# A change to a kernel

A Trainium2 kernel in raw Bass. Each change is traced through the code before it is run; then its result is given, and at the end why.

## The inputs

From the reference program:

~~~python
D_MODEL = 1024
BATCH = 1
SEQ = 256
DEPTH = 1
CHUNK = 64
D_MIX = D_MODEL
N_GROUPS = 4
GROUP_W = D_MIX // N_GROUPS
HEAD_DIM = 64
FOX_HEADS = GROUP_W // HEAD_DIM
FOX_DH = HEAD_DIM
Q_BLOCK = 128
FOX_BIAS_INIT = 2.0
GDN_HEADS = GROUP_W // HEAD_DIM
GDN_DK = HEAD_DIM
GDN_DV = HEAD_DIM
GDN_CONV = 4
HG_HEADS = GROUP_W // HEAD_DIM
HG_DK = HEAD_DIM
HG_DV = HEAD_DIM
HG_KW = HG_HEADS * HG_DK
GLA_HEADS = GROUP_W // HEAD_DIM
GLA_DV = HEAD_DIM
GLA_DK = HEAD_DIM // 2
GLA_KW = GLA_HEADS * GLA_DK
GLA_RANK = 16
GLA_NORM = 16.0
LA_BLOCK = 16
D_FF = ((8 * D_MODEL // 3 + 255) // 256) * 256
FFN_CONV = 3
EPS = 1e-6
IN_SIZES = (
    3 * GROUP_W, FOX_HEADS,
    3 * GROUP_W, GDN_HEADS, GDN_HEADS, GROUP_W,
    HG_KW, HG_KW, GROUP_W, GROUP_W,
    2 * GLA_KW, GROUP_W, GLA_RANK, GROUP_W,
)
IN_COLS = sum(IN_SIZES)
A_HEADS = 8
A_HEAD_DIM = 64
A_WIDTH = A_HEADS * A_HEAD_DIM
MOBA_BLOCK = 256
MOBA_TOPK = 3
MOBA_Q_CHUNK = 32
B_HEADS = 8
B_NOPE = 64
B_ROPE = 32
def setup_inputs(seed=0):
    out = dict(first_inputs(seed))
    for name, value in second_inputs(seed + 1).items():
        if name != "x":
            out[name + "_2"] = value
    return out
def setup_inputs(seed=0):
    import zlib
    import numpy as np
    out = dict(_drawn_inputs(seed))
    spreads = {}
    factors = {'fox_b_f': 19.006,
     'gla_b_gk': 4.737,
     'ffn_conv_b': 4.253,
     'mix_norm_g_2': 8.0,
     'q_norm_g_2': 8.0,
     'kv_norm_g_2': 8.0,
     'ffn_norm_g_2': 43.766,
     'final_norm_g_2': 7.497}
    for name, (base, spread) in spreads.items():
        noise = np.random.default_rng([zlib.crc32(name.encode()), seed]).standard_normal(out[name].shape)
        drawn = base * np.exp(spread * noise) if base else spread * noise
        out[name] = jnp.asarray(drawn.astype(out[name].dtype))
    for name, factor in factors.items():
        out[name] = (out[name] * factor).astype(out[name].dtype)
    return out
~~~

## The kernel

This version passes the check below. Parts that the changes do not touch are left out, as marked.

~~~python
import itertools
import math
import numpy as np
import concourse.bass as bass
from concourse import mybir
F32 = mybir.dt.float32
F16 = mybir.dt.float16
I32 = mybir.dt.int32
U32 = mybir.dt.uint32
ALU = mybir.AluOpType
ACT = mybir.ActivationFunctionType
AX = mybir.AxisListType
S = 256
D = 1024
EPS = 1e-6
BIG = 1e30
TWO_PI = 2.0 * math.pi
PI_A = 6.28125
PI_B = 0.00193500518798828125
PI_C = TWO_PI - PI_A - PI_B
# ... lines 21 to 35 stand in the diff
LA_LEAST = -60000.0
ACT_UP = 4.0
# ... lines 38 to 67 left out
        parts.append(np.ascontiguousarray(a, dtype=np.float32))
# ... lines 69 to 136 left out
    def take(self, pe, *use, hold=False, counted=True, evictions=1):
        b = self.order.pop(0)
        if not hold:
            self.order.append(b)
        if self.uses[b]:
            pe.wait_ge(self.emptied[b], self.uses[b])
        self.uses[b] += evictions
        self.fills[b] += counted
        self.of[use] = (b, self.uses[b], self.fills[b])
        return self.tiles[b]
    def give(self, *use):
        self.order.append(self.of[use][0])
    def tile(self, *use):
        return self.tiles[self.of[use][0]]
    def fill(self, *use):
        return self.filled[self.of[use][0]]
    def empty(self, *use):
        return self.emptied[self.of[use][0]]
    def full(self, *use):
        b, _, n = self.of[use]
        return self.filled[b], n
    def free(self, *use):
        b, n, _ = self.of[use]
        return self.emptied[b], n
    def left(self, *use):
        b, n, _ = self.of[use]
        return self.emptied[b], n - 1
class Arena:
    def __init__(self, tensor, at, end):
        self.t, self.at, self.end = tensor, at, end
    def take(self, *shape):
        n = int(np.prod(shape))
        assert self.at + n <= self.end, (self.at, n, self.end)
        ap = self.t[:, self.at:self.at + n]
        self.at += n
        if len(shape) == 2:
            return ap.rearrange("p (a b) -> p a b", a=shape[0])
        if len(shape) == 3:
            return ap.rearrange("p (a b c) -> p a b c", a=shape[0], b=shape[1])
        return ap
class Memory:
    pass
def memory(nc):
# ... lines 180 to 184 left out
    m.rows = sbuf("rows", NROWS)
    m.X = sbuf("X", 2 * D)[:, :].rearrange("p (t n) -> p t n", t=2)
    m.HT = sbuf("HT", 2 * D)[:, :].rearrange("p (c n) -> p c n", c=8)
    m.MIX = m.HT.rearrange("p c n -> p (c n)").rearrange("p (t n) -> p t n", t=2)
    m.ring = sbuf("ring", NSLOTS * SLOT)
    m.small = small = sbuf("small", 1024)
    m.positions = sbuf("positions", 2)[:, :]
    END = 33920
# ... lines 193 to 201 left out
    m.ss = [tempo.take(4) for _ in range(4)]
    m.gdn_rstd = tempo.take(2, 8)
    m.beta, m.g, m.sp, m.xa = (tempo.take(2, 4) for _ in range(4))
# ... lines 205 to 215 left out
    m.fin = K(m, "half")[:, 12:16]
    m.xs = [whole(0), whole(10240), whole(22528), whole(14336)]
# ... lines 218 to 233 left out
        for _ in range(2):
# ... lines 235 to 250 left out
    squared = a.at
# ... lines 252 to 267 left out
        at = lent.at
        m.Kl[n] = []
        for _ in range(2):
# ... lines 271 to 284 left out
    m.ang, m.kk, m.posf = a.take(2, 48), a.take(2, 48), a.take(2)
# ... lines 286 to 323 left out
    def f16(ap, *shape):
# ... lines 325 to 327 left out
        if len(shape) == 3:
            return ap.rearrange("p (a b c) -> p a b c", a=shape[0], b=shape[1])
        if len(shape) == 4:
            return ap.rearrange("p (a b c d) -> p a b c d", a=shape[0], b=shape[1], c=shape[2])
# ... lines 332 to 338 stand in the diff
    late = [a.take(512), small[:, 0:512]]
    m.late = [x_.rearrange("p (j n) -> p j n", j=2) for x_ in late]
    m.Wh, m.Wl = ([f16(x_[:, 256 * k:256 * (k + 1)], 2, 256) for k in range(2)]
                  for x_ in (t[:, 32768:33280], small[:, 512:1024]))
    m.slots16 = f16(small[:, 512:1024], 4, 256)
    m.iota2 = f16(m.cst[:, 128:256], 128, 2)
    x_ = m.X.rearrange("p t n -> p (t n)")
    ht = m.HT.rearrange("p c n -> p (c n)")
    m.halves_h, m.halves_l = ([f16(b_[:, 1024 * i:1024 * (i + 1)]) for b_ in (x_, spare, ht)] for i in range(2))
# ... lines 348 to 354 stand in the diff
    m.top = [a.take(16, 16) for _ in range(2)]
    m.idx = [a.take(16, 16) for _ in range(2)]
# ... lines 357 to 363 left out
    m.numbers = a.take(256).bitcast(F16).rearrange("p (s h n) -> p s h n", s=2, h=8)
    m.starts = f16(a.take(16), 16, 2)
# ... lines 366 to 374 stand in the diff
    return m.cst[:, a:a + n]
def C(m, name, i=0, n=1):
    a, _ = COL_AT[name]
# ... lines 378 to 382 left out
    at = FIRST_AT[name]
# ... lines 384 to 392 left out
def two(ap):
    return ap.rearrange("p (h n) -> p h n", h=2)
# ... lines 395 to 402 left out
class Loads:
    def __init__(self, d, ring, s):
        self.ring, self.s = ring, s
        self.src, self.at = [], {}
# ... lines 407 to 426 left out
        for q in range(64):
            self.u[q] = len(self.src)
            self.src.append(d["expert_u"][q])
# ... lines 430 to 442 stand in the diff
    pass
def by_turns(*gens):
# ... lines 445 to 454 left out
    for _ in by_turns(*gens):
# ... lines 456 to 460 left out
    for i, _ in enumerate(first):
# ... lines 462 to 467 left out
    for n, _ in enumerate(gdn):
        for _ in range(2 if n < 18 else 1):
            next(side, None)
    for _ in side:
# ... lines 472 to 476 left out
        for _ in range({"behind": 1, "front": 0, "between": 1 + last}[place]):
            for attention in steps:
                next(attention, None)
        for _ in range(n):
            next(filler)
        for _ in range({"behind": 0, "front": 2, "between": 1 - last}[place]):
# ... lines 483 to 485 left out
    for _ in range(3):
        next(conv)
    for _ in range(4):
        next(first)
    run(conv)
UN = 1.0 / (W_UP * X_UP)
UN_Y = 1.0 / (W_UP * ACT_UP)
SPLIT_OF = {"w_up": 0, "w_down": 22, "w_in2": 33, "w_a": 49, "w_b": 51, "w_out2": 53, "w_query": 57}
def tensor_program(k):
    pe, s, m, ps, ld = k.nc.tensor, k.s, k.m, k.ps, k.ld
    ident, ones = K(m, "ident"), K(m, "ones")
    HT = m.HT
# ... lines 498 to 500 left out
    def norm_tile(n, t):
        for q in range(2):
            b = ps.take(pe, "norm", n, t, q)
            pe.wait_ge(s["norm_half_a" if q == 0 else "norm_half_b"], 2 * n + t + 1)
            for i in range(4):
                c = 4 * q + i
                tr = pe.transpose(b[:, i * 128:(i + 1) * 128], m.xs[n][:, t, c * 128:(c + 1) * 128], ident)
            tr.then_inc(ps.fill("norm", n, t, q), 1)
    def normed(n):
# ... lines 510 to 523 stand in the diff
        for g, t in order:
            w = widths[g]
            b = ps.take(pe, name, g, t)
            ts_ = slice(t * 128, (t + 1) * 128)
            for c in range(chunks):
# ... lines 529 to 531 left out
                mov = [x_.rearrange("p (c n) -> p c n", n=w)[:, c % 4, :] for x_ in k.split_buffer(j, 4 * w)]
                mm = three(b[:, 0:w], [x_[:, c, ts_] for x_ in hT], mov, c == 0, c == chunks - 1)
            mm.then_inc(ps.fill(name, g, t), 1)
            yield
    def project_pieces(name, hT, widths, first, chunks=8, buffer=k.split_buffer, split=s["split_lo"]):
        n = chunks // 4
        for g, w in enumerate(widths):
            for half in range(n):
                j = first + n * g + half
                mov = [x_.rearrange("p (c n) -> p c n", n=w) for x_ in buffer(j, 4 * w)]
                for t in range(2):
# ... lines 543 to 548 left out
                    if half == n - 1:
                        mm.then_inc(ps.fill(name, g, t), 1)
# ... lines 551 to 578 left out
    def turn(use, srcs, rows=128, evictions=1):
        b = ps.take(pe, *use, evictions=evictions)
        for i, src in enumerate(srcs):
            tr = pe.transpose(b[0:rows, i * 128:(i + 1) * 128], src, ident)
# ... lines 583 to 588 left out
    def attention(p, n_heads, rows, vN, base, lag=1):
# ... lines 590 to 668 left out
        for n, (src, at) in enumerate(((m.kn, 1), (m.kb, 1), (m.qn, 2), (m.qi, 2))):
# ... lines 670 to 864 left out
        for n, src in enumerate((P1(m, "fox_q"), P1(m, "fox_k"))):
# ... lines 866 to 947 left out
        for n, src in enumerate((m.P2[:, :, 0:512], m.P2[:, :, 512:1024])):
# ... lines 949 to 957 left out
        for n, _ in enumerate(heads_done):
# ... lines 959 to 986 left out
        for n, src in enumerate((m.QN, m.KF)):
# ... lines 988 to 1003 left out
        for n, _ in enumerate(pieces):
# ... lines 1005 to 1018 left out
    for _ in range(2):
# ... lines 1020 to 1023 left out
    for _ in range(4):
# ... lines 1025 to 1027 left out
    fill = filler()
# ... lines 1029 to 1035 left out
    for _ in range(3):
# ... lines 1037 to 1052 left out
    for t in range(2):
        for q4 in range(4):
            b = ps.take(pe, "sub", t, q4)
            if (t, q4) == (0, 0):
                pe.wait_ge(*ld.landed(ld.at["sub"]))
# ... lines 1058 to 1063 left out
            mm.then_inc(ps.fill("sub", t, q4), 1)
    def expert_in_whole(q):
        w = ld.slot(ld.u[q]).rearrange("p (j c n) -> p j c n", j=2, c=8)
        b = ps.take(pe, "u", q)
# ... lines 1068 to 1074 stand in the diff
        w_h, w_l = (x_[kk].rearrange("p (j c n) -> p j c n", j=2, c=8) for x_ in (m.halves_h, m.halves_l))
        b = ps.take(pe, "u", q)
        between = gates(GATES_IN[q]) if q in GATES_IN else iter(())
# ... lines 1078 to 1085 stand in the diff
    def slots(t):
        b = ps.take(pe, "slots", t)
        pe.wait_ge(s["slots_named"], t + 1)
        pe.transpose(b[:, 0:128], m.selidx[t][:, 0, :], ident)
        pe.transpose(b[:, 128:256], m.selidx[t][:, 1, :], ident)
        pe.transpose(b[:, 256:384], m.slot_gate[t].rearrange("p h k -> p (h k)"),
                     ident).then_inc(ps.fill("slots", t), 1)
    def gates(g):
        oh1, oh2 = m.oh1[g % 2], m.oh2[g % 2]
        for hf in range(2):
# ... lines 1096 to 1098 left out
            for i in range(4):
                for part in range(2):
# ... lines 1101 to 1103 left out
                    if (i, part) == (3, 1):
                        mm.then_inc(ps.fill("G", g, hf), 1)
                    yield
    for q in range(64):
        if q < WHOLE:
            expert_in_whole(q)
        else:
            expert_in(q)
# ... lines 1112 to 1137 stand in the diff
    steps, variances = [0], [0]
    def step(ins):
# ... lines 1140 to 1142 left out
    def after(n):
        nv.wait_ge(s["vector_step"], n)
# ... lines 1145 to 1147 left out
    def variance(name, ap, scale):
        nv.tensor_scalar(ap, ap, scale, EPS, ALU.mult, ALU.add).then_inc(s["variance"], 1)
        variances[0] += 1
        k.power[name] = variances[0]
    def evict(use, dst, src, scale=None):
        nv.wait_ge(*ps.full(*use))
        if scale is None:
            nv.tensor_copy(dst, src).then_inc(ps.empty(*use), 1)
        else:
            nv.tensor_scalar(dst, src, scale, None, ALU.mult).then_inc(ps.empty(*use), 1)
    def norm_var(n, t):
        ss = m.ss[n][:, 2 * t:2 * t + 1]
# ... lines 1160 to 1163 left out
    def norm_scaled(n, t):
        nv.wait_ge(s["rstd"], k.power["norm", n, t])
        if n == 0:
            nv.wait_ge(s[f"x{t}_landed"], 16)
        nv.tensor_scalar(m.xs[n][:, t, 512:1024], m.X[:, t, 512:1024], m.ss[n][:, 2 * t:2 * t + 1], None,
                         ALU.mult).then_inc(s["norm_half_b"], 1)
    def norm_turned(n, t):
# ... lines 1171 to 1175 left out
        ins.then_inc(ps.empty("norm", n, t, 1), 1)
# ... lines 1177 to 1188 left out
        nv.scalar_tensor_tensor(out=lo, in0=ld.slot(i), scalar=W_UP, in1=hi,
                                op0=ALU.mult, op1=ALU.subtract).then_inc(s["split_lo"], 1)
    def head_var(name, src, sq, ss, n_heads, width, mean=True):
# ... lines 1192 to 1196 left out
    def out_norm(p, gain, at, gated, parts=2):
# ... lines 1198 to 1219 left out
        nv.scalar_tensor_tensor(out=dst, in0=x, scalar=-1.0, in1=x, op0=ALU.mult,
                                op1=ALU.min).then_inc(s["soft_in"], 1)
    def log_sigmoid(n, dst, x):
        nv.wait_ge(s["soft_ln"], n)
        return nv.scalar_tensor_tensor(out=dst, in0=x, scalar=0.0, in1=dst, op0=ALU.min, op1=ALU.subtract)
    def attention(p, n_heads, scale, base, lag=1, parts=1):
# ... lines 1226 to 1282 left out
        nv.scalar_tensor_tensor(out=lo, in0=ld.slot(j), scalar=W_UP, in1=hi,
                                op0=ALU.mult, op1=ALU.subtract).then_inc(s["first_lo"], 1)
# ... lines 1285 to 1331 left out
        g, sp, xa, beta = m.g, m.sp, m.xa, m.beta
# ... lines 1333 to 1345 left out
        squared = step(nv.tensor_tensor(m.gdn_sq, m.qkv[:, :, 0:512], m.qkv[:, :, 0:512], ALU.mult))
# ... lines 1347 to 1350 left out
        nv.scalar_tensor_tensor(out=g, in0=sp, scalar=-1.0, in1=m.ea.unsqueeze(1).broadcast_to([128, 2, 4]),
                                op0=ALU.mult, op1=ALU.mult).then_inc(s["gdn_g"], 1)
# ... lines 1353 to 1543 left out
        at = FIRST_AT["fox_q"]
# ... lines 1545 to 1575 left out
    def whole_T(name, dst, at=0, chunks=8):
# ... lines 1577 to 1581 left out
        x_ = m.X[:, t, g * 512:(g + 1) * 512]
        nv.wait_ge(*ps.full(name, g, t))
        nv.scalar_tensor_tensor(out=x_, in0=ps.tile(name, g, t)[:, :], scalar=1.0 if name == "out" else UN_Y, in1=x_,
                                op0=ALU.mult, op1=ALU.add).then_inc(ps.empty(name, g, t), 1)
# ... lines 1586 to 1608 left out
        ang, kk, posf = m.ang, m.kk, m.posf
# ... lines 1610 to 1637 left out
        nv.scalar_tensor_tensor(out=m.al[:, i, :], in0=m.us[i % 4][:, 0, :], scalar=ACT_UP, in1=m.ah[:, i, :],
                                op0=ALU.mult, op1=ALU.subtract).then_inc(s["act_lo"], 1)
# ... lines 1640 to 1643 left out
        for kk in range(2):
# ... lines 1645 to 1665 left out
        for hf in range(2):
# ... lines 1667 to 1687 left out
        at = (slice(None), slice(c0, c0 + 4), slice(t * 128, (t + 1) * 128))
        nv.wait_ge(*ps.left(*use))
        nv.scalar_tensor_tensor(out=lo[at], in0=four(ps.tile(*use)[:, :]), scalar=ACT_UP, in1=hi[at], op0=ALU.mult,
                                op1=ALU.subtract).then_inc(ps.empty(*use), 1)
# ... lines 1692 to 1759 left out
        nv.scalar_tensor_tensor(out=ap, in0=ps.tile(name, g, t)[:, :], scalar=UN_Y, in1=ap, op0=ALU.mult,
                                op1=ALU.mult).then_inc(ps.empty(name, g, t), 1)
# ... lines 1762 to 1805 left out
        ins = nv.tensor_scalar(ckv[:, t, :], ckv[:, t, :], m.rk[:, t, :], None, ALU.mult)
# ... lines 1807 to 1810 left out
    fill = filler()
# ... lines 1812 to 1853 left out
    def choose(t):
        sl, top, idx, best, pos = m.sl[t], m.top[t], m.idx[t], m.best[t], m.pos[t]
        cand = m.cand[:, :, 0:NCAND]
        for h in range(8):
            if h % 2 == 0:
                nv.wait_ge(*ps.free("sub", t, h // 2))
            two = (2 * h, 2 * h + 1)
# ... lines 1861 to 1865 left out
        for h in range(0, 8, 2):
            two = (h, h + 1)
# ... lines 1868 to 1872 left out
    def name_slots(t):
        gate, best, pos = m.slot_gate[t], m.best[t], m.pos[t]
        nv.wait_ge(s["chosen"], t + 1)
        nv.tensor_tensor(gate, best, best[:, :, 0:1].broadcast_to([128, 8, 16]),
                         ALU.subtract).then_inc(s["gate_in"], 1)
# ... lines 1878 to 1900 left out
        shape = [128, 64, 16, 2]
        for i, (places, op) in enumerate(((m.starts, ALU.is_le), (m.iota2[:, 0:16, :], ALU.is_equal))):
# ... lines 1903 to 1912 left out
            c = step(nv.tensor_tensor(eq[:, :, 0:16], eq[:, :, 0:16], eq[:, :, 16:32], ALU.add))
            after(c)
# ... lines 1915 to 1920 stand in the diff
        c = step(nv.reciprocal(m.gsum, m.gsum))
        after(c)
        nv.tensor_tensor(gate, gate, m.gsum.unsqueeze(2).broadcast_to([128, 8, 16]),
                         ALU.mult).then_inc(s["slots_named"], 1)
        yield
    def slots_evicted(t):
        b = ps.tile("slots", t)
        sl_ = slice(t * 128, (t + 1) * 128)
        nv.wait_ge(*ps.full("slots", t))
# ... lines 1930 to 1932 left out
        nv.scalar_tensor_tensor(out=m.slots16[:, 3, sl_], in0=b[:, 256:384], scalar=G_UP, in1=m.slots16[:, 2, sl_],
                                op0=ALU.mult, op1=ALU.subtract).then_inc(ps.empty("slots", t), 1)
# ... lines 1935 to 1937 left out
    def expert_lo(n):
        i, kk = k.expert(n), n % 3
        nv.wait_ge(s["expert_hi"], n + 1)
# ... lines 1941 to 1952 stand in the diff
        nv.tensor_tensor(oh1, numbers, of[0], ALU.is_equal)
        after(c)
        c = step(nv.tensor_tensor(oh2[:, 1], oh2[:, 0], of[3], ALU.mult))
        after(c)
        nv.tensor_tensor(oh2[:, 0], oh2[:, 0], of[2], ALU.mult).then_inc(s["one_hots"], 1)
    def weigh(g):
        n = 2 * k.answered(g)
        nv.wait_ge(*ps.free("u", k.answered(g) - 1))
        for hf in range(2):
            e = m.answers[:, 0:n, 8 * g + 4 * hf:8 * g + 4 * hf + 4]
            nv.wait_ge(*ps.left("G", g, hf))
            nv.scalar_tensor_tensor(out=e, in0=ps.tile("G", g, hf)[:, :].rearrange("p (t j) -> p j t", t=4)[:, 0:n, :],
                                    scalar=1.0 / G_UP, in1=e, op0=ALU.mult,
                                    op1=ALU.mult).then_inc(ps.empty("G", g, hf), 1)
# ... lines 1967 to 1973 stand in the diff
        for hf in range(2):
            nv.wait_ge(*ps.free("G", n // 8 - 1, hf))
# ... lines 1976 to 1982 stand in the diff
    after(c)
    nv.scalar_tensor_tensor(out=m.starts, in0=K(m, "iota")[:, 0:16].unsqueeze(2).broadcast_to([128, 16, 2]),
                            scalar=16.0, in1=rows.unsqueeze(2).broadcast_to([128, 16, 2]), op0=ALU.mult,
                            op1=ALU.min).then_inc(s["iota"], 1)
    for _ in range(8):
# ... lines 1988 to 1990 left out
    for _ in range(2):
        next(chosen)
    expert_lo(1)
    for q in range(WHOLE, 64):
# ... lines 1995 to 1999 left out
        for _ in range(SEARCH.get(q, 0)):
            next(chosen)
        if q - 1 in GATES_IN:
            weigh(GATES_IN[q - 1])
        if q == 63:
            w_lo(0)
            w_lo(1)
# ... lines 2007 to 2050 stand in the diff
    def step(ins):
        ins.then_inc(s["scalar_step"], 1)
        steps[0] += 1
        return steps[0]
    def after(n):
        na.wait_ge(s["scalar_step"], n)
# ... lines 2057 to 2059 left out
    def evict(use, dst, src, scale=None):
        na.wait_ge(*ps.full(*use))
        if scale is None:
            na.copy(dst, src).then_inc(ps.empty(*use), 1)
        else:
            na.activation(dst, src, ACT.Copy, scale=scale).then_inc(ps.empty(*use), 1)
    def norm_square(n, t, *added):
        for hf in range(2):
            na.wait_ge(*added[hf % len(added)])
            hs_ = slice(hf * 512, (hf + 1) * 512)
            ins = na.activation(m.xs[n][:, t, hs_], m.X[:, t, hs_], ACT.Square,
                                accum_out=m.ss[n][:, 2 * t + hf:2 * t + hf + 1])
        ins.then_inc(s["norm_squared"], 1)
    def norm_scaled(n, t):
        na.wait_ge(s["rstd"], k.power["norm", n, t])
        na.activation(m.xs[n][:, t, 0:512], m.X[:, t, 0:512], ACT.Copy,
                      scale=m.ss[n][:, 2 * t:2 * t + 1]).then_inc(s["norm_half_a"], 1)
    def norm_turned(n, t):
        b = ps.tile("norm", n, t, 0)
        na.wait_ge(*ps.full("norm", n, t, 0))
        for i in range(4):
            ins = na.activation(m.HT[:, i, t * 128:(t + 1) * 128], b[:, i * 128:(i + 1) * 128], ACT.Copy,
                                scale=C(m, ("norm1", "norm2", "mix", "ffn")[n], i))
        ins.then_inc(ps.empty("norm", n, t, 0), 1)
# ... lines 2084 to 2091 left out
        hi, _ = k.split_buffer(j, ld.src[i].shape[1])
# ... lines 2093 to 2095 left out
        na.activation(hi, ld.slot(i), ACT.Copy, scale=W_UP).then_inc(s["split_hi"], 1)
# ... lines 2097 to 2100 left out
        na.activation(ap, ap, ACT.Ln, bias=1.0).then_inc(s["soft_ln"], 1)
    def attention(p, n_heads, base, lag=1, parts=1):
        sums, mx, sc = m.sums[p], m.mx[p], m.sc[p]
        sem = "moba" if p == "fox" else p
        def scores(h):
            na.wait_ge(s[sem + "_max"], base + h + 1)
            for i, at in enumerate((slice(0, 128), slice(128, 384))):
                ins = na.activation(sc[h % 3][:, at], sc[h % 3][:, at], ACT.Exp, bias=mx[:, 2 * h + i:2 * h + i + 1],
                                    accum_out=sums[:, 2 * h + i:2 * h + i + 1])
# ... lines 2110 to 2139 left out
        hi, _ = k.first_buffer(i, ld.src[j].shape[1])
# ... lines 2141 to 2145 left out
        na.activation(hi, ld.slot(j), ACT.Copy, scale=W_UP).then_inc(s["first_hi"], 1)
# ... lines 2147 to 2272 left out
        for n, _ in enumerate(decayed("hg", 2)):
# ... lines 2274 to 2330 left out
        for kk in range(2):
# ... lines 2332 to 2388 left out
        at = (slice(None), slice(c0, c0 + 4), slice(t * 128, (t + 1) * 128))
# ... lines 2390 to 2429 left out
    fill = filler()
# ... lines 2431 to 2454 left out
    def expert_hi(n):
        i, kk = k.expert(n), n % 3
        na.wait_ge(*ld.landed(i))
# ... lines 2458 to 2463 left out
        elif n >= 67 - WHOLE:
            na.wait_ge(s["v_done"], n - 66 + WHOLE)
        na.activation(m.halves_h[kk], ld.slot(i), ACT.Copy, scale=W_UP).then_inc(s["expert_hi"], 1)
    def gelu(q):
        n = k.gated(q)
        src = ps.tile("u", q)[:, :].rearrange("p (j n) -> p j n", j=2)
        scale = 1.0 if q < WHOLE else UN
        na.wait_ge(*ps.full("u", q))
        if n:
# ... lines 2473 to 2484 stand in the diff
                          ps.tile("G", g, hf)[:, :].rearrange("p (t j) -> p j t", t=4)[:, n:128, :],
                          ACT.Copy, scale=1.0 / G_UP).then_inc(ps.empty("G", g, hf), 1)
# ... lines 2487 to 2497 stand in the diff
        for t in range(2):
            if q == EXP_AFTER[t]:
                na.wait_ge(s["gate_in"], t + 1)
                na.activation(m.slot_gate[t], m.slot_gate[t], ACT.Exp).then_inc(s["gate_exp"], 1)
        expert_hi(q + 3 - WHOLE)
        if q in GATES_IN:
            keep_gates(GATES_IN[q])
    na.wait_ge(s["late_weighed"], 64 - LATE)
    for q in range(64):
        if q + 2 < 64:
# ... lines 2508 to 2526 stand in the diff
    def phase(n):
        ng.drain().then_inc(s["phase"], 1)
        ng.wait_ge(s["phase"], 4 * n)
    def power(ap, name=None):
# ... lines 2531 to 2534 left out
        ng.tensor_tensor(ap, ap, K(m, "half")[:, 0:n], ALU.pow).then_inc(s["rstd"], 1)
# ... lines 2536 to 2547 left out
        for _ in range(24):
# ... lines 2549 to 2565 left out
        for _ in range(6):
# ... lines 2567 to 2587 left out
        for _ in range(8):
# ... lines 2589 to 2617 left out
        for _ in range(3):
# ... lines 2619 to 2622 left out
        for _ in range(3):
# ... lines 2624 to 2627 left out
        for _ in range(3):
# ... lines 2629 to 2632 left out
        for _ in range(6):
# ... lines 2634 to 2637 left out
    for _ in range(4):
# ... lines 2639 to 2666 left out
    def choose(t):
# ... lines 2668 to 2674 left out
        for h in range(8):
            ng.wait_ge(s["halves_chosen"], 8 * t + h + 1)
            for r0, r1, w, at in ((0, WIDE, 16, 0), (WIDE, 16, 2, 16 * WIDE)):
                n = r1 - r0
                ins = ng.tensor_tensor(m.cand[:, h, at:at + n * w].rearrange("p (a b) -> p a b", a=n),
# ... lines 2680 to 2691 stand in the diff
    read += [(s["first_lo"], i + 1) for i in range(14)]
    read += [(s["out_half"], g + 1) for g in range(2)]
# ... lines 2694 to 2698 left out
    for i, src in enumerate(ld.src):
        if i == ld.at["w_in_n"]:
            sp.dma_start(m.cst[:, 576:NCONST], k.d["consts"][:, 576:NCONST]).then_inc(s["rest_landed"], 16)
            sp.dma_start(m.rows[:, :], k.d["rows"]).then_inc(s["rest_landed"], 16)
        if i == ld.at["sub"]:
            for g in range(2):
                for t in range(2):
                    sp.wait_ge(*ps.free("out2", g, t))
            for t in range(2):
# ... lines 2708 to 2730 stand in the diff
    k.s = Sems(nc)
    k.m = memory(nc)
    k.ps = Banks(nc, k.s)
    k.ld = Loads(d, k.m.ring, k.s)
    k.power = {}
# ... lines 2736 to 2762 left out
    k.kept = nc.dram_tensor("x_kept", (2, 128, D), F32, kind="Internal").ap()
# ... lines 2764 to 2774 left out
    flat, at = [], 0
# ... lines 2776 to 2780 left out
def kernel(**inputs):
# ... lines 2782 to 2788 left out
    at, part = 0, {}
# ... lines 2790 to 2805 left out
    row = np.concatenate([x["fox_on_g"][0], x["gdn_on_g"][0], x["hg_on_g"][0], x["gla_on_g"][0], x["gdn_a_log"][0],
                          x["gdn_dt_bias"][0], x["fox_b_f"][0], x["gla_b_gk"][0]])
    up = x["w_up"][0].reshape(1024, 2, 22, 128).transpose(0, 2, 1, 3).reshape(1024, 5632)
# ... lines 2809 to 2815 stand in the diff
        "cols": cols,
        "rows": np.tile(row[None, :], (128, 1)),
# ... lines 2818 to 2828 left out
        "w_query_t": lay_n(x["w_peer_query_2"][0], [256] * 8, per=8),
        "sub_t": subs.transpose(3, 0, 1, 2).ravel(),
# ... lines 2831 to 2837 stand in the diff
    sent, d = {}, {}
    for name, arr in arrays.items():
        arr = np.ascontiguousarray(arr)
# ... lines 2841 to 2846 left out
~~~

## The check

Each version is built for the chip and then run in the instruction-level simulator with its race detector on. The run must end, and the outputs must be finite and agree with the reference within bounds. A version can fail by a data race, a semaphore race, a deadlock, NaN or inf, wrong values, a read of memory that it has not written, or a refusal by the build. The simulator fills memory that was never written with NaN and refuses most reads of bytes that still belong to an earlier tile. The race detector takes semaphore waits and drains, with what follows from them, as order. Queue order serves between TensorE's matmuls and transposes, except in the row-tile case below; on another engine it does not order a compute instruction's write after an earlier compute instruction's read, whatever the distance. It also counts as data races, when nothing orders them, two engines on one PSUM bank and 32-partition quadrant, reads included; two matmuls from different row tiles of one tiling mode into one bank and quadrant; and two Pool instructions in which different Q7 cores both read or both write the same 16 partitions, the cores being counted from each operand's start partition. A wait on an engine's compute instruction covers its earlier compute instructions. Most reads of SBUF or PSUM bytes last written under another tensor's name are refused, padding included.

## Change 1, to the kernel above

~~~diff
--- before.py
+++ after.py
@@ -21,15 +21,22 @@
 ROUND = 12582912.0
 SLOT = 2048
 NSLOTS = 5
+NG = 32
+NT = S - NG
+NK = 128 // NG
+GROUPS = NT // 8
 WHOLE = 3
 LATE = 26
 SLOTS_AFTER = (10, 24)
 EXP_AFTER = (6, 20)
-GATES_IN = {LATE + 35 * g // 31: g for g in range(32)}
+GATES_IN = {LATE + 35 * g // (GROUPS - 1): g for g in range(GROUPS)}
 SEARCH = {3: 1, 4: 1, 5: 2, 6: 1, 7: 1, 8: 2, 9: 1, 10: 2, 11: 1, 12: 1, 13: 1, 14: 1, 15: 2, 16: 2, 17: 1, 18: 1,
           19: 2, 20: 1, 21: 1, 22: 2}
 WIDE = 5
 NCAND = 16 * WIDE + 2 * (16 - WIDE)
+ROWS_IN = [min(NG, 5 * (q + 1) // 4) for q in range(64)]
+ROWS_OUT = [max(0, min(NG, q - 26)) for q in range(64)]
+ROW_GELU = 26
 OPENINGS = {4: 0, 5: 0, 6: 0, 8: 1, 9: 1, 10: 1, 13: 2, 14: 2, 15: 2, 16: 2}
 W_UP = 64.0
 LA_UP = 16.0
@@ -332,7 +339,7 @@
         return ap
     spare = m.ring[:, 4 * SLOT:5 * SLOT]
     lent = m.ring[:, 3 * SLOT:4 * SLOT]
-    m.answers = t[:, 0:32768].rearrange("p (j n) -> p j n", n=256)
+    m.answers = t[:, 0:128 * NT].rearrange("p (j n) -> p j n", n=NT)
     at0, _ = CONST_AT["causal"]
     a = Arena(m.cst, at0, NCONST)
     m.xh, m.xl = (f16(a.take(1024), 8, 256) for _ in range(2))
@@ -348,7 +355,14 @@
     a = Arena(t, 32768, END)
     m.oh1 = [f16(a.take(512), 4, 128, 2) for _ in range(2)]
     m.oh2 = [f16(lent[:, 1024 * k:1024 * (k + 1)], 2, 4, 128, 2) for k in range(2)]
-    a = Arena(t, 19968, 32768)
+    g = Arena(t, 128 * NT, 32768)
+    m.h_rows = g.take(1024)
+    m.row_sums = m.h_rows
+    m.fetched = [g.take(1024) for _ in range(3)]
+    g = Arena(t, 33792, END)
+    m.row_at = g.take(NG).bitcast(U32)
+    m.row_gate, m.row_dots, m.row_sel = (g.take(NG) for _ in range(3))
+    a = Arena(t, 16384, 128 * NT)
     m.qq = a.take(16, 256)
     m.sl = [a.take(16, 128) for _ in range(2)]
     m.s2 = [a.take(128) for _ in range(2)]
@@ -366,9 +380,11 @@
     m.selidx = [a.take(2, 128) for _ in range(2)]
     m.slot_gate = [a.take(8, 16) for _ in range(2)]
     m.gsum = a.take(8)
+    m.places = a.take(128).bitcast(U32)
     m.eq = [f16(m.qq[:, 8 + 4 * i:12 + 4 * i, :].rearrange("p a n -> p (a n)"), 64, 32) for i in range(2)]
     m.res, m.junk, m.X_back = whole(0), whole(2 * D), whole(4 * D)
     m.final_gain = t[:, 6 * D:7 * D]
+    m.acc_kept = t[:, 8192:8192 + 8 * NT].rearrange("p (c n) -> p c n", c=8)
     return m
 def K(m, name):
     a, n = CONST_AT[name]
@@ -430,13 +446,19 @@
             self.k.append(q % 3)
         for q in range(64):
             self.v[q] = len(self.src)
-            self.src.append(d["expert_v"][q])
+            self.src.append(d["expert_v"][256 * q:256 * (q + 1)].rearrange("(j p) n -> p j n", j=2))
             self.k.append((1, 2, 0, 3)[q % 4])
         self.nth = [self.k[:i + 1].count(k) for i, k in enumerate(self.k)]
         self.before = [max((j for j in range(i) if self.k[j] == k), default=None) for i, k in enumerate(self.k)]
     def slot(self, i):
         k = self.k[i]
-        return self.ring[:, k * SLOT:k * SLOT + self.src[i].shape[1]]
+        n = math.prod(self.src[i].shape[1:])
+        return self.ring[:, k * SLOT:k * SLOT + n]
+    def landing(self, i):
+        src = self.src[i]
+        if len(src.shape) == 2:
+            return self.slot(i)
+        return self.slot(i).rearrange("p (j n) -> p j n", j=src.shape[1])
     def landed(self, i):
         return self.s[f"slot{self.k[i]}_landed"], 16 * self.nth[i]
 class Kernel:
@@ -510,14 +532,14 @@
         for t in range(2):
             for q in range(2):
                 pe.wait_ge(*ps.free("norm", n, t, q))
-    def three(out_, stat, mov, start, stop, between=None):
-        pe.matmul(out_, stat[0], mov[0], start=start, stop=False)
+    def three(out_, stat, mov, start, stop, between=None, shared=False):
+        pe.matmul(out_, stat[0], mov[0], start=start, stop=False, skip_group_check=shared)
         if between:
             next(between, None)
-        pe.matmul(out_, stat[0], mov[1], start=False, stop=False)
+        pe.matmul(out_, stat[0], mov[1], start=False, stop=False, skip_group_check=shared)
         if between:
             next(between, None)
-        return pe.matmul(out_, stat[1], mov[0], start=False, stop=stop)
+        return pe.matmul(out_, stat[1], mov[0], start=False, stop=stop, skip_group_check=shared)
     def by_tiles(g0, groups):
         return [(g, t) for t in range(2) for g in range(g0, g0 + groups)]
     def project_split(name, hT, widths, first, order, chunks=8):
@@ -1068,7 +1090,7 @@
         pe.wait_ge(*ld.landed(ld.u[q]))
         for j in range(2):
             for c in range(8):
-                mm = pe.matmul(b[:, j * 256:(j + 1) * 256], w[:, j, c, :], HT[:, c, :], start=(c == 0), stop=(c == 7))
+                mm = pe.matmul(b[:, j * 256:j * 256 + NT], w[:, j, c, :], HT[:, c, NG:256], start=(c == 0), stop=(c == 7))
         mm.then_inc(ps.fill("u", q), 1)
     def expert_in(q):
         kk = (q - WHOLE) % 3
@@ -1078,8 +1100,8 @@
         pe.wait_ge(s["expert_lo"], q - WHOLE + 1)
         for j in range(2):
             for c in range(8):
-                mm = three(b[:, j * 256:(j + 1) * 256], (w_h[:, j, c, :], w_l[:, j, c, :]),
-                           (m.xh[:, c, :], m.xl[:, c, :]), c == 0, c == 7, between if 8 * j + c >= 4 else None)
+                mm = three(b[:, j * 256:j * 256 + NT], (w_h[:, j, c, :], w_l[:, j, c, :]),
+                           (m.xh[:, c, NG:256], m.xl[:, c, NG:256]), c == 0, c == 7, between if 8 * j + c >= 4 else None)
         mm.then_inc(ps.fill("u", q), 1)
         for _ in between:
             pass
@@ -1112,26 +1134,49 @@
         if q in SLOTS_AFTER:
             slots(SLOTS_AFTER.index(q))
     acc = [ps.take(pe, "acc", i, hold=True, counted=False) for i in range(4)]
-    def expert_out(q, places):
+    def expert_out(q, banks):
         kk = (64 - WHOLE + q) % 3
-        w_h, w_l = (x_[kk].rearrange("p (j n) -> p j n", j=2) for x_ in (m.halves_h, m.halves_l))
-        for j in range(2):
-            for t, hf in places:
-                cs, ts_ = slice(hf * 512, (hf + 1) * 512), slice(t * 128, (t + 1) * 128)
-                mm = three(acc[2 * t + hf][:, :], (m.Wh[q % 2][:, j, ts_], m.Wl[q % 2][:, j, ts_]),
-                           (w_h[:, j, cs], w_l[:, j, cs]), q == 0 and j == 0, q == 63 and j == 1)
+        w_h, w_l = (x_[kk].rearrange("p (j c n) -> p j c n", j=2, c=8) for x_ in (m.halves_h, m.halves_l))
+        for i in banks:
+            for j in range(2):
+                for odd in range(2):
+                    c = 2 * i + odd
+                    mm = three(acc[i][:, odd * 256:odd * 256 + NT], (w_h[:, j, c, :], w_l[:, j, c, :]),
+                               (m.Wh[q % 2][:, j, 0:NT], m.Wl[q % 2][:, j, 0:NT]), (q, j, odd) == (0, 0, 0),
+                               (q, j) == (63, 1), shared=True)
         return mm
     def expert_out_ready(q):
         pe.wait_ge(s["expert_lo"], 64 - WHOLE + q + 1)
         pe.wait_ge(s["w_lo"], q + 1)
+    def kept_turned(i):
+        pe.wait_ge(*ps.free("acc", i))
+        for t in range(2):
+            rows = min(128, NT - 128 * t)
+            for c in (2 * i, 2 * i + 1):
+                tr = pe.transpose(ps.tile("fin", t, i // 2)[0:rows, (c % 4) * 128:(c % 4 + 1) * 128],
+                                  m.acc_kept[:, c, 128 * t:128 * t + rows], ident)
+            if i % 2:
+                tr.then_inc(ps.fill("fin", t, i // 2), 1)
     for q in range(62):
         expert_out_ready(q)
-        expert_out(q, [(t, hf) for t in range(2) for hf in range(2)]).then_inc(s["v_done"], 1)
-    for places in ([(0, 0), (0, 1)], [(1, 0)], [(1, 1)]):
+        expert_out(q, range(4)).then_inc(s["v_done"], 1)
+    for i in range(4):
         for q in (62, 63):
             expert_out_ready(q)
-            mm = expert_out(q, places)
+            mm = expert_out(q, [i])
         mm.then_inc(s["v_done"], 1)
+        if i == 0:
+            for t in range(2):
+                for hf in range(2):
+                    ps.take(pe, "fin", t, hf)
+            pe.wait_ge(s["row_sel"], 1)
+            pe.wait_ge(s["rows_used"], 2 * NG)
+            for hf in range(2):
+                pe.matmul(ps.tile("fin", 1, hf)[128 - NG:128, :], m.row_sel, m.row_sums[:, hf * 512:(hf + 1) * 512],
+                          start=True, stop=True)
+        else:
+            kept_turned(i - 1)
+    kept_turned(3)
 def vector_program(k):
     nv, s, m, ps, ld = k.nc.vector, k.s, k.m, k.ps, k.ld
     ident = K(m, "ident")
@@ -1915,6 +1960,10 @@
             c = step(nv.tensor_reduce(m.selidx[t][:, i, :].rearrange("p (k two) -> p k two", two=2),
                                       eq[:, :, 0:16].rearrange("p k (a two) -> p k two a", two=2), AX.X, ALU.add))
             yield
+        if t == 0:
+            after(c)
+            nv.scalar_tensor_tensor(out=m.places[0:NG, :], in0=m.selidx[0][0:NG, 1, :], scalar=128.0,
+                                    in1=m.selidx[0][0:NG, 0, :], op0=ALU.mult, op1=ALU.add)
         nv.wait_ge(s["gate_exp"], t + 1)
         c = step(nv.tensor_reduce(m.gsum, gate, AX.X, ALU.add))
         after(c)
@@ -1941,12 +1990,12 @@
         nv.scalar_tensor_tensor(out=m.halves_l[kk], in0=ld.slot(i), scalar=W_UP, in1=m.halves_h[kk],
                                 op0=ALU.mult, op1=ALU.subtract).then_inc(s["expert_lo"], 1)
     def one_hots(g):
-        t0, oh1, oh2 = 8 * g, m.oh1[g % 2], m.oh2[g % 2]
+        t0, oh1, oh2 = NG + 8 * g, m.oh1[g % 2], m.oh2[g % 2]
         shape = [128, 4, 128, 2]
         numbers = m.iota2.unsqueeze(1).broadcast_to(shape)
         of = [m.slots16[:, i, t0:t0 + 8].rearrange("p (b n) -> p b n", b=4).unsqueeze(2).broadcast_to(shape)
               for i in range(4)]
-        nv.wait_ge(*ps.free("slots", g // 16))
+        nv.wait_ge(*ps.free("slots", t0 // 128))
         if g >= 2:
             nv.wait_ge(*ps.full("G", g - 2, 1))
         c = step(nv.tensor_tensor(oh2[:, 0], numbers, of[1], ALU.is_equal))
@@ -1967,7 +2016,7 @@
     def weigh_late(q):
         n = k.gated(q)
         w = m.answers[:, 2 * q:2 * q + 2, 0:n]
-        if n < 256:
+        if n < NT:
             nv.wait_ge(s["late"], q - LATE + 1)
         else:
             nv.wait_ge(*ps.free("u", q))
@@ -1976,7 +2025,31 @@
         nv.tensor_tensor(w, w, m.late[q % 2][:, :, 0:n], ALU.mult).then_inc(s["late_weighed"], 1)
     def w_lo(n):
         nv.wait_ge(s["w_hi"], n + 1)
-        nv.tensor_tensor(m.Wl[n % 2], m.answers[:, 2 * n:2 * n + 2, :], m.Wh[n % 2], ALU.subtract).then_inc(s["w_lo"], 1)
+        nv.tensor_tensor(m.Wl[n % 2][:, :, 0:NT], m.answers[:, 2 * n:2 * n + 2, :], m.Wh[n % 2][:, :, 0:NT],
+                         ALU.subtract).then_inc(s["w_lo"], 1)
+    def row_in(r):
+        kk = r % 3
+        nv.wait_ge(s[f"fetched{kk}_landed"], 16 * (r // 3 + 1))
+        if r == 0:
+            nv.wait_ge(s["h_rows"], 4)
+        nv.tensor_tensor_reduce(out=m.fetched[kk], in0=m.fetched[kk], in1=m.h_rows, scale=1.0, scalar=0.0, op0=ALU.mult,
+                                op1=ALU.add, accum_out=m.row_dots[:, r:r + 1]).then_inc(s["rows_used"], 1)
+    def row_weights():
+        nv.wait_ge(s["row_gelu"], 1)
+        nv.tensor_tensor(m.row_dots, m.row_dots, m.row_gate, ALU.mult).then_inc(s["row_weights"], 1)
+    def row_out(r):
+        n = NG + r
+        kk = n % 3
+        nv.wait_ge(s[f"fetched{kk}_landed"], 16 * (n // 3 + 1))
+        if r == 0:
+            nv.wait_ge(s["row_weights"], 1)
+            nv.wait_ge(s["rows_used"], NG)
+            ins = nv.tensor_scalar(m.row_sums, m.fetched[kk], m.row_dots[:, 0:1], None, ALU.mult)
+        else:
+            nv.wait_ge(s["rows_used"], n)
+            ins = nv.scalar_tensor_tensor(out=m.row_sums, in0=m.fetched[kk], scalar=m.row_dots[:, r:r + 1],
+                                          in1=m.row_sums, op0=ALU.mult, op1=ALU.add)
+        ins.then_inc(s["rows_used"], 1)
     nv.tensor_copy(m.iota2, K(m, "iota").unsqueeze(2).broadcast_to([128, 128, 2])).then_inc(s["iota"], 1)
     rows = m.pa[:, 0:16]
     c = step(nv.tensor_scalar(rows, K(m, "iota")[:, 0:16], 2.0, 14.0 * WIDE, ALU.mult, ALU.add))
@@ -2007,44 +2080,60 @@
         if q > LATE:
             weigh_late(q - 1)
     weigh_late(63)
+    nv.tensor_reduce(m.row_sel, ident.rearrange("p (k f) -> p f k", k=NK), AX.X, ALU.add).then_inc(s["row_sel_one"], 1)
+    nv.wait_ge(s["row_sel_one"], 1)
+    nv.tensor_scalar(m.row_sel, m.row_sel, W_UP, None, ALU.mult).then_inc(s["row_sel"], 1)
+    rows_in, rows_out = 0, 0
     for q in range(64):
         if q + 2 < 64:
             expert_lo(64 - WHOLE + q + 2)
             w_lo(q + 2)
+        for r in range(rows_in, ROWS_IN[q]):
+            row_in(r)
+        for r in range(rows_out, ROWS_OUT[q]):
+            if r == 0:
+                row_weights()
+            row_out(r)
+        rows_in, rows_out = ROWS_IN[q], ROWS_OUT[q]
     ss = m.fin
-    nv.wait_ge(s["x_back"], 32)
+    def acc_out(i):
+        nv.wait_ge(s["v_done"], 63 + i)
+        nv.tensor_copy(m.acc_kept[:, 2 * i:2 * i + 2, :],
+                       two(ps.tile("acc", i)[:, :])[:, :, 0:NT]).then_inc(ps.empty("acc", i), 1)
     def x_final(t, hf):
         hs_ = slice(hf * 512, (hf + 1) * 512)
-        nv.scalar_tensor_tensor(out=m.X_back[:, t, hs_], in0=ps.tile("acc", 2 * t + hf)[:, :], scalar=1.0 / W_UP,
+        nv.wait_ge(*ps.full("fin", t, hf))
+        nv.scalar_tensor_tensor(out=m.X_back[:, t, hs_], in0=ps.tile("fin", t, hf)[:, :], scalar=1.0 / W_UP,
                                 in1=m.X_back[:, t, hs_], op0=ALU.mult, op1=ALU.add).then_inc(s["x_final"], 1)
+    def gained(t, hf, after_x):
+        hs_ = slice(hf * 512, (hf + 1) * 512)
+        nv.wait_ge(s["x_final"], after_x)
+        nv.tensor_tensor(m.res[:, t, hs_], m.X_back[:, t, hs_], m.final_gain[:, hs_],
+                         ALU.mult).then_inc(s["last_gain"], 1)
     def final_var(t):
         s_ = ss[:, 2 * t:2 * t + 1]
-        nv.wait_ge(s["final_squared"], t + 1)
+        nv.wait_ge(s["final_squared"], t + 3)
         c = step(nv.tensor_tensor(s_, s_, ss[:, 2 * t + 1:2 * t + 2], ALU.add))
         after(c)
         variance(("final", t), s_, 1.0 / D)
-    nv.wait_ge(s["v_done"], 63)
+    acc_out(1)
+    nv.wait_ge(s["x_back"], 48)
+    nv.wait_ge(s["final_gain_landed"], 16)
     x_final(0, 0)
+    x_final(1, 0)
+    gained(0, 0, 1)
+    gained(1, 0, 2)
     x_final(0, 1)
+    x_final(1, 1)
+    gained(0, 1, 3)
     final_var(0)
-    nv.wait_ge(s["v_done"], 64)
-    x_final(1, 0)
-    nv.wait_ge(s["rstd"], k.power["final", 0])
-    nv.wait_ge(s["final_gain_landed"], 16)
-    nv.scalar_tensor_tensor(out=m.res[:, 0, :], in0=m.X_back[:, 0, :], scalar=ss[:, 0:1], in1=m.final_gain,
-                            op0=ALU.mult, op1=ALU.mult).then_inc(s["result"], 1)
-    nv.wait_ge(s["v_done"], 65)
-    x_final(1, 1)
-    nv.wait_ge(s["x_final"], 4)
-    for hf in range(2):
-        hs_ = slice(hf * 512, (hf + 1) * 512)
-        ins = nv.tensor_tensor(m.res[:, 1, hs_], m.X_back[:, 1, hs_], m.final_gain[:, hs_], ALU.mult)
-        ins.then_inc(s["last_gain"], 1)
-        if hf == 0:
-            final_var(1)
-    nv.wait_ge(s["rstd"], k.power["final", 1])
-    nv.wait_ge(s["last_gain"], 1)
-    nv.tensor_scalar(m.res[:, 1, 0:512], m.res[:, 1, 0:512], ss[:, 2:3], None, ALU.mult).then_inc(s["result"], 1)
+    gained(1, 1, 4)
+    final_var(1)
+    for t in range(2):
+        nv.wait_ge(s["rstd"], k.power["final", t])
+        nv.wait_ge(s["last_gain"], t + 1)
+        nv.tensor_scalar(m.res[:, t, 0:512], m.res[:, t, 0:512], ss[:, 2 * t:2 * t + 1], None,
+                         ALU.mult).then_inc(s["result"], 1)
 def scalar_program(k):
     na, s, m, ps, ld = k.nc.scalar, k.s, k.m, k.ps, k.ld
     steps = [0]
@@ -2473,12 +2562,14 @@
             if q - LATE >= 2:
                 na.wait_ge(s["late_weighed"], q - LATE - 1)
             ins = na.activation(m.late[q % 2][:, :, 0:n], src[:, :, 0:n], ACT.Gelu, scale=scale)
-            ins.then_inc(s["late"] if n < 256 else ps.empty("u", q), 1)
-        if n < 256:
-            ins = na.activation(m.answers[:, 2 * q:2 * q + 2, n:256], src[:, :, n:256], ACT.Gelu, scale=scale)
+            ins.then_inc(s["late"] if n < NT else ps.empty("u", q), 1)
+        if n < NT:
+            ins = na.activation(m.answers[:, 2 * q:2 * q + 2, n:NT], src[:, :, n:NT], ACT.Gelu, scale=scale)
             ins.then_inc(ps.empty("u", q), 1)
     def keep_gates(g):
         n = 2 * k.answered(g)
+        if g == 0:
+            na.wait_ge(s["rows_placed"], 16 * 3 * NK)
         for hf in range(2):
             na.wait_ge(*ps.full("G", g, hf))
             na.activation(m.answers[:, n:128, 8 * g + 4 * hf:8 * g + 4 * hf + 4],
@@ -2487,11 +2578,11 @@
     def w_hi(n):
         if n >= 2:
             na.wait_ge(s["v_done"], n - 1)
-        na.copy(m.Wh[n % 2], m.answers[:, 2 * n:2 * n + 2, :]).then_inc(s["w_hi"], 1)
+        na.copy(m.Wh[n % 2][:, :, 0:NT], m.answers[:, 2 * n:2 * n + 2, :]).then_inc(s["w_hi"], 1)
     for q in range(64):
         if q == 63:
             for hf in range(2):
-                na.wait_ge(*ps.free("G", 31, hf))
+                na.wait_ge(*ps.free("G", GROUPS - 1, hf))
             w_hi(0)
             w_hi(1)
         gelu(q)
@@ -2508,19 +2599,36 @@
             w_hi(q + 2)
         if q + 3 < 64:
             expert_hi(64 - WHOLE + q + 3)
+        if q == ROW_GELU:
+            na.wait_ge(s["rows_used"], NG)
+            na.activation(m.row_dots, m.row_dots, ACT.Gelu).then_inc(s["row_gelu"], 1)
+    def acc_out(i):
+        na.wait_ge(s["v_done"], 63 + i)
+        na.copy(m.acc_kept[:, 2 * i:2 * i + 2, :],
+                two(ps.tile("acc", i)[:, :])[:, :, 0:NT]).then_inc(ps.empty("acc", i), 1)
+    def squared(t, hf, after_x):
+        hs_ = slice(hf * 512, (hf + 1) * 512)
+        na.wait_ge(s["x_final"], after_x)
+        na.activation(m.junk[:, t, hs_], m.X_back[:, t, hs_], ACT.Square,
+                      accum_out=m.fin[:, 2 * t + hf:2 * t + hf + 1]).then_inc(s["final_squared"], 1)
+    acc_out(0)
+    acc_out(2)
+    squared(0, 0, 1)
+    acc_out(3)
+    squared(1, 0, 2)
+    squared(0, 1, 3)
+    squared(1, 1, 4)
     for t in range(2):
-        for hf in range(2):
-            hs_ = slice(hf * 512, (hf + 1) * 512)
-            na.wait_ge(s["x_final"], 2 * t + hf + 1)
-            ins = na.activation(m.junk[:, t, hs_], m.X_back[:, t, hs_], ACT.Square,
-                                accum_out=m.fin[:, 2 * t + hf:2 * t + hf + 1])
-        ins.then_inc(s["final_squared"], 1)
-    na.wait_ge(s["last_gain"], 2)
-    na.wait_ge(s["rstd"], k.power["final", 1])
-    na.activation(m.res[:, 1, 512:1024], m.res[:, 1, 512:1024], ACT.Copy,
-                  scale=m.fin[:, 2:3]).then_inc(s["last_result"], 1)
-    na.wait_ge(s["last_result"], 1)
-    na.dma_start(k.out[0, 128:256, 512:1024], m.res[:, 1, 512:1024]).then_inc(s["out_stored"], 16)
+        na.wait_ge(s["last_gain"], t + 3)
+        na.wait_ge(s["rstd"], k.power["final", t])
+        na.activation(m.res[:, t, 512:1024], m.res[:, t, 512:1024], ACT.Copy,
+                      scale=m.fin[:, 2 * t:2 * t + 1]).then_inc(s["last_result"], 1)
+        na.wait_ge(s["last_result"], t + 1)
+        if t == 0:
+            na.dma_start(k.out[0, NG:NG + 128, 512:1024], m.res[:, 0, 512:1024]).then_inc(s["out_stored"], 16)
+        else:
+            na.dma_start(k.out[0, NG + 128:256, 512:1024], m.res[0:128 - NG, 1, 512:1024]).then_inc(s["out_stored"], 16)
+            na.dma_start(k.out[0, 0:NG, 512:1024], m.res[128 - NG:128, 1, 512:1024]).then_inc(s["out_stored"], 16)
 def gpsimd_program(k):
     ng, s, m, ps = k.nc.gpsimd, k.s, k.m, k.ps
     powers = [0]
@@ -2680,12 +2788,36 @@
                                        tv[:, h, 0, r0:r1].unsqueeze(2).broadcast_to([128, n, w]),
                                        tv[:, h, 1, 0:w].unsqueeze(1).broadcast_to([128, n, w]), ALU.add)
             ins.then_inc(s["candidates"], 1)
+    for i in range(NK):
+        ng.dma_start(m.h_rows[i * NG:(i + 1) * NG, :], m.xs[3][0:NG, 0, :]).then_inc(s["rows_placed"], 16)
+    ng.dma_start(m.fetched[2], k.d["ffn_g"]).then_inc(s["row_gain_landed"], 16)
     choose(0)
+    ng.wait_ge(s["slots_named"], 1)
+    for i in range(NK):
+        rows, at = slice(i * NG, (i + 1) * NG), slice(i * NG, (i + 1) * NG)
+        ng.dma_start(m.row_at[rows, :], m.places[0:NG, at]).then_inc(s["rows_placed"], 16)
+        ng.dma_start(m.row_gate[rows, :],
+                     m.slot_gate[0].rearrange("p h k -> p (h k)")[0:NG, at]).then_inc(s["rows_placed"], 16)
     choose(1)
+    ng.wait_ge(s["rows_placed"], 16 * 3 * NK)
+    ng.wait_ge(s["row_gain_landed"], 16)
+    for i in range(4):
+        at = slice(i * 256, (i + 1) * 256)
+        ng.tensor_tensor(m.h_rows[:, at], m.h_rows[:, at], m.fetched[2][:, at], ALU.mult).then_inc(s["h_rows"], 1)
+    for n in range(2 * NG):
+        if n == 2:
+            ng.wait_ge(s["h_rows"], 4)
+        if n >= 3:
+            ng.wait_ge(s["rows_used"], n - 2)
+        ng.indirect_dma_start(
+            out=m.fetched[n % 3], out_offset=None, in_=k.d["expert_rows" if n < NG else "expert_v"],
+            in_offset=bass.IndirectOffsetOnAxis(ap=m.row_at[:, n % NG:n % NG + 1], axis=0),
+        ).then_inc(s[f"fetched{n % 3}_landed"], 16)
     for t in range(2):
         power(m.fin[:, 2 * t:2 * t + 1])
 def sync_program(k):
     sp, s, m, ps, ld = k.nc.sync, k.s, k.m, k.ps, k.ld
+    kept = k.kept.rearrange("t p n -> (t p) n")
     for t in range(2):
         sp.wait_ge(s[f"x{t}_landed"], 16)
     read = [ps.full("conv", 0)]
@@ -2708,23 +2840,25 @@
                 sp.dma_start(k.kept[t], m.X[:, t, :]).then_inc(s["x_kept"], 16)
         if i == ld.v[40]:
             sp.wait_ge(s["v_done"], 30)
-            for t in range(2):
-                sp.dma_start(m.X_back[:, t, :], k.kept[t]).then_inc(s["x_back"], 16)
+            sp.dma_start(m.X_back[:, 0, :], kept[NG:NG + 128]).then_inc(s["x_back"], 16)
+            sp.dma_start(m.X_back[0:128 - NG, 1, :], kept[NG + 128:256]).then_inc(s["x_back"], 16)
+            sp.dma_start(m.X_back[128 - NG:128, 1, :], kept[0:NG]).then_inc(s["x_back"], 16)
             sp.dma_start(m.final_gain, k.d["final_g"]).then_inc(s["final_gain_landed"], 16)
         if i == ld.v[3]:
-            sp.wait_ge(*ps.full("G", 31, 1))
+            sp.wait_ge(*ps.full("G", GROUPS - 1, 1))
         if i == ld.at["w_out"] + 2:
             sp.wait_ge(s["gla_mixed"], 1)
         if i == ld.at["w_out"] + 3:
             sp.wait_ge(s["hg_mixed"], 1)
         if ld.before[i] is not None:
             sp.wait_ge(*read[ld.before[i]])
-        sp.dma_start(ld.slot(i), src).then_inc(s[f"slot{ld.k[i]}_landed"], 16)
+        sp.dma_start(ld.landing(i), src).then_inc(s[f"slot{ld.k[i]}_landed"], 16)
     sp.wait_ge(s["result"], 1)
-    sp.dma_start(k.out[0, 0:128, :], m.res[:, 0, :]).then_inc(s["out_stored"], 16)
+    sp.dma_start(k.out[0, NG:NG + 128, 0:512], m.res[:, 0, 0:512]).then_inc(s["out_stored"], 16)
     sp.wait_ge(s["result"], 2)
-    sp.dma_start(k.out[0, 128:256, 0:512], m.res[:, 1, 0:512]).then_inc(s["out_stored"], 16)
-    sp.wait_ge(s["out_stored"], 48)
+    sp.dma_start(k.out[0, NG + 128:256, 0:512], m.res[0:128 - NG, 1, 0:512]).then_inc(s["out_stored"], 16)
+    sp.dma_start(k.out[0, 0:NG, 0:512], m.res[128 - NG:128, 1, 0:512]).then_inc(s["out_stored"], 16)
+    sp.wait_ge(s["out_stored"], 96)
 def program(nc, d, out):
     k = Kernel()
     k.nc, k.d, k.out = nc, d, out
@@ -2809,7 +2943,8 @@
     down = x["w_down"][0].reshape(11, 2, 128, 1024).transpose(0, 2, 1, 3)
     subs = np.stack([x["peer_sub_keys_1_2"][0], x["peer_sub_keys_2_2"][0]], 1)
     eu = x["peer_expert_u_2"][0].reshape(128, 64, 2, 8, 128)
-    ev = x["peer_expert_v_2"][0].reshape(128, 64, 2048)
+    ur, ev = (x[n][0].reshape(128, 128, 1024).transpose(1, 0, 2).reshape(16384, 1024)
+              for n in ("peer_expert_u_2", "peer_expert_v_2"))
     arrays = {
         "x": x["x"],
         "consts": CONSTS,
@@ -2831,7 +2966,9 @@
         "w_gk": x["gla_w_gk"][0],
         "positions": x["positions_2"],
         "expert_u": eu.transpose(1, 4, 2, 3, 0).reshape(64, 128, 2048),
-        "expert_v": ev.transpose(1, 0, 2),
+        "expert_rows": ur,
+        "expert_v": ev,
+        "ffn_g": np.tile(x["ffn_norm_g_2"], (128, 1)),
         "final_g": np.tile(x["final_norm_g_2"][None, :], (128, 1)),
     }
     nc = bacc.Bacc("TRN2", target_bir_lowering=False, num_devices=1)
~~~

### Trace

1. The diff, in order.
- Constants: NG=32, NT=224, NK=4, GROUPS=28, `GATES_IN`, `ROWS_IN`, `ROWS_OUT`, `ROW_GELU`.
- Memory: `answers` becomes 128x224 words. `h_rows` and `fetched[0..2]` take 28672..32768, four row buffers take 33792..33920. The search arena moves to 16384..28672 and gains `places`. `acc_kept` is 8192..9984.
- Loads: `expert_v` is read as `(j p) n`; `landing` is added.
- Tensor: 224-token moving operands, transposed accumulators, `kept_turned`, "fin" banks, the `row_sel` matmul.
- Vector: `places`, shifted one-hots, `row_in`, `row_weights`, `row_out`, a new tail.
- Scalar: the `rows_placed` wait, `row_gelu`, a new tail.
- Pool: placing DMAs, gain multiply, 64 gathers.
- Sync and host: permuted residual, three stores, new arrays.

2. Arenas. `h_rows` plus three buffers is 4x1024 = 4096 words, exactly 28672..32768. The second arena is 4x32 = 128 words, exactly 33792..33920, and `oh1` ends at 32768+1024 = 33792. The search arena now has 12288 words; several of its takes are left out, so its total cannot be formed.

3. Does the new `answers` layout overwrite search data early? Before the first kept gate, Scalar writes rows up to about q=26, 448 words each, ending near 12096. That is below `xs[3]` (14336..16384) and the arena. `keep_gates(0)` then writes far rows, but first waits `s["rows_placed"], 16 * 3 * NK` = 192. The DMAs are 4 for `h_rows`, 4 for `row_at` and 4 for `row_gate`, or 12x16 = 192. They cover the reads of `xs[3]`, `places` and `slot_gate`. The search itself ends at q=22 on Vector, ahead of one-hot group 0, which the G banks depend on. Closed.

4. Index meaning. `eu` puts the first key on the partitions of `answers` and the second on its j. `places` is selidx[1]*128 + selidx[0], and the host transposes rows to second*128+first. The slice `256*q:256*(q+1)` as `(j p) n` gives j = second within the pair and p = first. All agree. `after(c)` orders the last selidx reduce before `places`, and `slots_named` comes from a later Vector instruction, so the Pool DMA wait covers it.

5. Gate groups. Group 0 is at q=26, group 27 at 26+35 = 61; the step 35/27 exceeds 1, so the keys stay distinct. `t0 = NG + 8*g` gives 32, then 128 at g=12, then 248 at g=27. Slot tile `t0 // 128` is 0, 1, 1, right for each. Columns 8g.. of `answers` match token minus 32. The largest gated count is 224 = NT, so `n < NT` ends properly.

6. The first Pool DMA reads `m.xs[3][0:NG, 0, :]`. Scalar and Vector write those halves with `norm_half_a` and `norm_half_b`, value 7 for n=3, t=0. Is there an order? No printed Pool line waits on either semaphore. Pool must already have passed its power steps for norm 3. If the t=1 variance was issued after both engines scaled t=0, that wait covers the writes. The Pool lines before `choose` and the Scalar and Vector order around norm 3 are left out. This stays open. Earlier users of 28672..32768 rest on the same unseen lines.

7. Gathers. n=0 and n=1 go to buffers 0 and 1. n=2 waits `h_rows` 4, because buffer 2 held the gain. n=3 waits `rows_used` 1, n=4 waits 2, n=63 waits 61, which is consumption of n-3. Landed waits are 16*(n//3+1): 16 for n=0, 176 for n=32, 352 for n=63. Only one gather per buffer is in flight, so the Trainium skill's DMA warning about two transfers sharing a semaphore does not bite. `h_rows` waits 192 and `row_gain_landed` 16 before the multiply, and `row_at` is covered by the same 192.

8. Vector rows. `ROWS_IN` is 1 at q=0, 17 at q=13 and 32 at q=25. Scalar at q=26 waits `rows_used` 32, then applies Gelu. Vector at q=27 first waits `w_hi` for n=29, issued by Scalar at q=27, after that Gelu. No cycle. `row_out(0)` overwrites `h_rows` after `rows_used` 32 and `row_weights` 1; `row_out(r)` waits 32+r. The last brings 64 = 2*NG, the tensor wait. In-order visibility, which the skill's Vector page warns about, is met by these waits.

9. Can Pool's `slots_named` wait before `choose(1)` deadlock? Vector must name tile 0 without tile 1's candidates. `slots(0)` is scheduled after q=10 and the Exps at q=6 and 20, which fits naming tile 0 before tile 1's candidates. The generator body is left out; the schedule shows no cycle.

10. Accumulators. Bank i holds chunks 2i and 2i+1 at columns 0..223 and 256..479. The only start is (q,j,odd)=(0,0,0), and it covers all 128 partitions. The skill's PSUM page states that this clears the whole bank's bits, so the odd half's first write overwrites and later ones add. Interleaved groups are not cleared.

11. `v_done`: 62 in the loop, then 63, 64, 65, 66. `acc_out(i)` waits 63+i. `kept_turned(i)` waits `free("acc", i)`. Four banks remain for "fin" beside the four held. Tile 1 gets 96 transposed rows at partitions 0..95, and the matmul writes [32,512] at partition 96, an allowed column tile. Its stationary operand is [128,32], all rows. TensorE queue order serves. `row_sel[p,f]` is 64 where p mod 32 = f, and `x_final` divides by 64. "fin" fills come at i=1 and i=3 for each t, one per use.

12. Tail. x_final order is (0,0),(1,0),(0,1),(1,1); `gained` and `squared` wait 1 to 4 in that order. `final_var(t)` waits 3 then 4, and final_squared 3 and 4 are the second halves of t=0 and t=1. `last_gain` 1 and 2 are the first halves, 3 and 4 the second, as Vector and Scalar wait. `x_back` is 3x16 = 48. Stores are three on Sync and three on Scalar, 96. Rows 32..159, 160..255 and 0..31 match loads, tiles and stores.

13. Overwrites at the end. `X_back` and the gain reach word 7168, which is answers row 32, n=16; the load waits `v_done` 30. `acc_kept` covers rows 36..44 and is written after `v_done` 63. `res` and `junk` follow `x_final`. Each is closed by those waits.

14. Weighing. All printed counts, shapes and lifetimes close. The riskiest new access is the Pool DMA from `xs[3]`, whose order rests on lines outside the printed ones; if they are insufficient, a data race is met first. The search arena's space is a smaller doubt. For the gather ring, the riskiest printed reuse, `ng.wait_ge(s["rows_used"], n - 2)` closes it. The forecast is a pass, with a data race as the main alternative.

Verdict before the run: it passes the check (chance of passing: 64 in 100).

### Result

The version passed the check.

## Why change 1 passed

A near version failed with a data race:

~~~text
PsumBankConflict: PSUM bank conflict (core 0): Activation READ(bank3) and the earlier DVE READ(bank3) both use PSUM bank 3, partitions 0-31, and nothing orders them: the earlier instruction is DVE instruction #1482 and engine Activation is only synchronized with DVE instructions through #1481.
Prior Instruction I-14699 : DVE TensorCopy wait:S[v_done]>=63 out=[dt.float32@arena_set+8416:[[33920, 128], [1, 224]]] in=[dt.float32@bank3_set+256:[[512, 128], [1, 224]]]  update:S[acc_kept_dve]++1
Current Instruction I-16434 : ACT TensorCopy wait:S[v_done]>=63 out=[dt.float32@arena_set+8192:[[33920, 128], [1, 224]]] in=[dt.float32@bank3_set:[[512, 128], [1, 224]]]  update:S[acc_kept_act]++1
~~~

From that version to this one:

~~~diff
--- before.py
+++ after.py
@@ -1150,6 +1150,5 @@
         pe.wait_ge(s["w_lo"], q + 1)
     def kept_turned(i):
-        pe.wait_ge(s["acc_kept_act"], i + 1)
-        pe.wait_ge(s["acc_kept_dve"], i + 1)
+        pe.wait_ge(*ps.free("acc", i))
         for t in range(2):
             rows = min(128, NT - 128 * t)
@@ -2100,5 +2099,6 @@
     def acc_out(i):
         nv.wait_ge(s["v_done"], 63 + i)
-        nv.tensor_copy(m.acc_kept[:, 2 * i + 1, :], ps.tile("acc", i)[:, 256:256 + NT]).then_inc(s["acc_kept_dve"], 1)
+        nv.tensor_copy(m.acc_kept[:, 2 * i:2 * i + 2, :],
+                       two(ps.tile("acc", i)[:, :])[:, :, 0:NT]).then_inc(ps.empty("acc", i), 1)
     def x_final(t, hf):
         hs_ = slice(hf * 512, (hf + 1) * 512)
@@ -2117,6 +2117,5 @@
         after(c)
         variance(("final", t), s_, 1.0 / D)
-    for i in range(3):
-        acc_out(i)
+    acc_out(1)
     nv.wait_ge(s["x_back"], 48)
     nv.wait_ge(s["final_gain_landed"], 16)
@@ -2124,5 +2123,4 @@
     x_final(1, 0)
     gained(0, 0, 1)
-    acc_out(3)
     gained(1, 0, 2)
     x_final(0, 1)
@@ -2607,5 +2605,6 @@
     def acc_out(i):
         na.wait_ge(s["v_done"], 63 + i)
-        na.copy(m.acc_kept[:, 2 * i, :], ps.tile("acc", i)[:, 0:NT]).then_inc(s["acc_kept_act"], 1)
+        na.copy(m.acc_kept[:, 2 * i:2 * i + 2, :],
+                two(ps.tile("acc", i)[:, :])[:, :, 0:NT]).then_inc(ps.empty("acc", i), 1)
     def squared(t, hf, after_x):
         hs_ = slice(hf * 512, (hf + 1) * 512)
@@ -2613,6 +2612,6 @@
         na.activation(m.junk[:, t, hs_], m.X_back[:, t, hs_], ACT.Square,
                       accum_out=m.fin[:, 2 * t + hf:2 * t + hf + 1]).then_inc(s["final_squared"], 1)
-    for i in range(3):
-        acc_out(i)
+    acc_out(0)
+    acc_out(2)
     squared(0, 0, 1)
     acc_out(3)
~~~

The near version broke in the emptying of the four accumulators. Each `acc` bank holds two 224-column halves, and both `acc_out` helpers wait only for `v_done` 63+i, so any bank emptied by both engines is read by both with nothing between them.

The near version did that. Vector copied columns 256.. and Scalar columns 0.. of the same bank. The message shows DVE I-14699 and Activation I-16434, both `wait:S[v_done]>=63`, both on bank 3, partitions 0-31, unordered. Different columns do not help. The PSUM page says two engines on one bank and quadrant collide, reads included; the message applies the same rule.

Here one engine empties a whole bank: `acc_out(1)` on Vector, `acc_out(0)`, `acc_out(2)` and `acc_out(3)` on Scalar. The copy of both halves, `two(ps.tile("acc", i)[:, :])[:, :, 0:NT]`, makes that possible. One increment of `ps.empty("acc", i)` matches the default of one eviction, and `pe.wait_ge(*ps.free("acc", i))` holds the transposes of `acc_kept` until that bank is copied. Vector and Scalar may still read at once, but in different banks, which the PSUM page reports clean.

On a chip. No chip run of this version is shown, and a pass in the simulator leaves that open.

The trace in hindsight. The forecast was right. The recounts agree: 12 placing DMAs give 192, gather waits reach 61 and 352, `v_done` reaches 66, six stores give 96.

Steps 10 and 11 carried the accumulator part, but for the emptying they checked only `v_done` and `free("acc", i)`. They never asked which engine reads which bank, the risk the near version's run exposed, so that part of the pass was not closed.

Steps 6 and 9 rested on left-out lines, and step 2 left the search arena unsummed. The pass settles for the checker the `xs[3]` order, the `slots_named` wait and the arena's space.

To carry over. When the emptying of a PSUM bank is divided between Scalar and Vector, list the engine that reads each bank and 32-partition quadrant: two engines on different columns of one bank and quadrant, released by the same semaphore value with nothing between them, still collide.
